# A change to a kernel

A Trainium2 kernel in raw Bass. Each change is traced through the code before it is run; then its result is given, and at the end why.

## The inputs

From the reference program:

~~~python
D_MODEL = 1024
BATCH = 1
SEQ = 1024
DEPTH = 1
DEC_BATCH = 8
DEC_SEQ = 1
PAST_LEN = 1024
PAGE_SIZE = 128
HEAD_DIM = 64
H_FOX = 6
H_SB = 6
FOX_W = H_FOX * HEAD_DIM
SB_W = H_SB * HEAD_DIM
D_LRU = D_MODEL - FOX_W - SB_W
LRU_BLOCKS = 4
LRU_BW = D_LRU // LRU_BLOCKS
LRU_C = 8.0
LRU_CONV = 4
D_FF = 2816
FFN_CONV = 3
Q_BLOCK = 128
DN_ALPHA = (2 * DEPTH) ** 0.25
DN_BETA = (8 * DEPTH) ** -0.25
LN_EPS = 1e-5
FGATE_BIAS = 3.0
IN_SIZES = (FOX_W, FOX_W, FOX_W, H_FOX, SB_W, SB_W, SB_W, D_LRU, D_LRU)
IN_SCALES = (1.0, 1.0, DN_BETA, 1.0, 1.0, 1.0, DN_BETA, 1.0, 1.0)
IN_SPLITS = tuple(int(v) for v in np.cumsum(IN_SIZES)[:-1])
kernel_name = "hybrid_fox_sb_rglru_step"
~~~

The reference program's inputs, by name, type and shape:

~~~text
x_prompt: float32 [1, 1024, 1024]
x_sample: float32 [8, 1, 1024]
cache_fox_k: float32 [1, 80, 128, 6, 64]
cache_fox_v: float32 [1, 80, 128, 6, 64]
cache_fox_logf: float32 [1, 80, 128, 6]
cache_sb_k: float32 [1, 80, 128, 6, 64]
cache_sb_v: float32 [1, 80, 128, 6, 64]
state_lru_h: float32 [1, 8, 256]
state_lru_conv: float32 [1, 8, 3, 256]
state_ffn_conv: float32 [1, 8, 2, 2816]
page_table: int32 [8, 8]
c_prompt: float32 [1, 1024]
c_sample: float32 [8, 1024]
w_ada: float32 [1, 1024, 6144]
b_ada: float32 [1, 6144]
w_in: float32 [1, 1024, 2822]
b_fgate: float32 [1, 6]
w_lru_conv: float32 [1, 4, 256]
b_lru_conv: float32 [1, 256]
w_rgate: float32 [1, 4, 64, 64]
b_rgate: float32 [1, 256]
w_igate: float32 [1, 4, 64, 64]
b_igate: float32 [1, 256]
lru_lambda: float32 [1, 256]
w_out: float32 [1, 1024, 1024]
ln1_g: float32 [1, 1024]
ln1_b: float32 [1, 1024]
w_up: float32 [1, 1024, 5632]
w_ffn_conv: float32 [1, 3, 2816]
b_ffn_conv: float32 [1, 2816]
w_down: float32 [1, 2816, 1024]
ln2_g: float32 [1, 1024]
ln2_b: float32 [1, 1024]
~~~

## The kernel

This version passes the check below. Parts that the changes do not touch are left out, as marked.

~~~python
import concourse.bass as bass
from concourse import mybir
from concourse.alu_op_type import AluOpType as ALU
from contextlib import ExitStack
F32 = mybir.dt.float32
F32R = mybir.dt.float32r
I32 = mybir.dt.int32
ACT = mybir.ActivationFunctionType
AX = mybir.AxisListType
ds = bass.ds
P = 128
def hybrid_step(nc, i, o):
    SEQ, D = i["x_prompt"].shape[1:]
    NB = i["x_sample"].shape[0]
# ... lines 15 to 17 left out
    KT = D // P
    TT = SEQ // P
    HD = i["cache_fox_k"].shape[4]
    H = i["cache_fox_k"].shape[3]
    W = H * HD
    WT = W // P
    DL = i["state_lru_h"].shape[2]
    LT = DL // P
    DFF = i["w_down"].shape[1]
    FT = DFF // P
    NPG = i["page_table"].shape[1]
    NPOOL = i["cache_fox_k"].shape[1]
    NC = NB + 1
# ... lines 31 to 34 left out
    assert CH * NCH == TOK and CH % 2 == 0
    w_in = i["w_in"][0].rearrange("(k p) n -> p k n", p=P)
    w_ada = i["w_ada"][0].rearrange("(k p) n -> p k n", p=P)
    with ExitStack() as ctx:
        def sb(name, shape, dt=F32):
            return ctx.enter_context(nc.sbuf_tensor(name, shape, dt))
        def sem(name):
            return ctx.enter_context(nc.semaphore(name))
        def sems(name, n):
            return [sem(f"{name}{k}") for k in range(n)]
        f_scr = nc.dram_tensor("f_scr", [2, H, SEQ], F32).ap()
        sq_scr = nc.dram_tensor("sq_scr", [NB, 2 * W], F32).ap()
        ps = ctx.enter_context(nc.psum_tensor("ps", [P, 8, 512], F32))
        psA, psB, psT = ps[:, 0:3], ps[:, 3:6], ps[:, 6:8]
        proj_ps = (psA, psB)
# ... lines 50 to 58 stand in the diff
        NVB = 4 * FT
        NVC = NB * 3 * LT + NB * LT
        NVD = NB * 2 * FT
        vecT = sb("vecT", [P, NVA + NVB + NVC + NVD])
        w_raw = sb("w_raw", [P, 4, KT, P])
        w_hi = sb("w_hi", [P, 2, KT, P], F32R)
        w_lo = sb("w_lo", [P, 2, KT, P], F32R)
        misc = sb("misc", [P, TOK])
        ada_rows = misc[:, 0:1024].rearrange("c (a n) -> c a n", a=2)
        ones = sb("ones", [P, 1])
        sel = sb("sel", [P, NC])
        ln_st = sb("ln_st", [P, 2, 16])
        stA = ExitStack()
        def sbA(name, shape, dt=F32):
            return stA.enter_context(nc.sbuf_tensor(name, shape, dt))
        table = sbA("table", [1, NB * NPG], I32)
# ... lines 75 to 77 left out
        stV = ExitStack()
        vec_rows = stV.enter_context(nc.sbuf_tensor("vec_rows", [P, 6, P], F32))
        cT = stV.enter_context(nc.sbuf_tensor("cT", [P, KT, 32], F32))
        stV.close()
# ... lines 82 to 86 left out
        st = ExitStack()
        x_rows = st.enter_context(nc.sbuf_tensor("x_rows", [P, TT, D], F32))
        st.close()
        st7 = ExitStack()
        def sb7(name, shape, dt=F32):
            return st7.enter_context(nc.sbuf_tensor(name, shape, dt))
        r_t = sb7("r_t", [P, LT, TOK])
# ... lines 94 to 120 left out
        xs_rows = xrT[0:NB, 1, 0:D]
        h_full = xgT[:, :, 0:512]
# ... lines 123 to 125 left out
        w_ada1 = st8a.enter_context(nc.sbuf_tensor("w_ada1", [P, 2, KT, 512], F32))
# ... lines 127 to 156 left out
        at = (WT + 1) * R48
# ... lines 158 to 172 left out
        A_SLH = A_SLC + NB * 3 * LT
        A_SFC = NVA + NVB + NVC
        resT = sb("resT", [P, KT, TOK])
        st8 = ExitStack()
        def sb8(name, shape, dt=F32):
            return st8.enter_context(nc.sbuf_tensor(name, shape, dt))
        wo_hi = sb8("wo_hi", [P, KT - 2, KT, P], F32R)
        wo_lo = sb8("wo_lo", [P, KT - 2, KT, P], F32R)
        x_hat = sb8("x_hat", [P, 3, D])
        xs_hat = sb8("xs_hat", [NB, 2, D])
# ... lines 183 to 186 left out
        st8.close()
        GMAX = 6
        GROUPS = []
        while sum(GROUPS) < FT:
            left = -(-(FT - sum(GROUPS)) // GMAX)
            GROUPS.append(-(-(FT - sum(GROUPS)) // left))
        st9 = ExitStack()
        def sb9(name, shape, dt=F32):
            return st9.enter_context(nc.sbuf_tensor(name, shape, dt))
# ... lines 196 to 199 left out
        u_g = sb9("u_g", [P, TOK])
        ffn_cols = sb9("ffn_cols", [P, FT, 2 + NB])
        g_tmp = sb9("g_tmp", [P, NB])
        ffn_2 = sb9("ffn_2", [2 + NB, 2, 8, P])
        st9.close()
        ln2g, ln2b = u_a[:, 0:D], u_c[:, 0:D]
        ffn_rows = (ffn_2[:, 0], ffn_2[:, 1], misc[0:2 + NB, 0:8 * P].rearrange("r (f p) -> r f p", p=P))
        y_tile = (u_g[:, 0:D], w_raw[:, 2].rearrange("p k n -> p (k n)"), w_raw[:, 3].rearrange("p k n -> p (k n)"))
# ... lines 208 to 221 stand in the diff
        s_aev = sem("s_aev")
        s_one = sem("s_one")
        s_xt = sem("s_xt")
        s_hf = sem("s_hf")
        s_hhi = sem("s_hhi")
        s_hlo = sem("s_hlo")
        s_hs = sem("s_hs")
        s_wl = sems("s_wl", 2)
        s_whi = sem("s_whi")
        s_wlo = sem("s_wlo")
        s_pm = sem("s_pm")
# ... lines 233 to 237 left out
        s_kl = sems("s_kl", 2)
        s_ql = sems("s_ql", 2)
# ... lines 240 to 244 left out
        s_tab = sem("s_tab")
# ... lines 246 to 255 left out
        s_vl = sems("s_vl", 2 * NPG)
        d_v = sem("d_v")
        d_ac = sem("d_ac")
        g_wl = sems("g_wl", 2)
# ... lines 260 to 262 left out
        g_ev = sems("g_ev", 2)
        o_pm = sem("o_pm")
        o_ev = sem("o_ev")
        n_x = sems("n_x", 2)
# ... lines 267 to 287 left out
        y_s = sems("y_s", 3)
# ... lines 289 to 322 left out
        PRE = NCH * PHASES[0]
# ... lines 324 to 349 left out
        def halves(u):
            t, qb, c = UNITS[u]
            if qb < 4:
                at = 2 * qb % 8
                return at, at + 1
            at = (8 + 4 * (qb - 4)) % 8
# ... lines 356 to 362 left out
        at = PRE
# ... lines 364 to 378 left out
        order = [("k", 0)]
# ... lines 380 to 396 left out
        def dense_bank(u):
            return (psA[:, 2], psB[:, 2])[u % 2] if u < PRE else ps_dense
        def score_bank(u):
            return ps[:, u % 2 * 2:u % 2 * 2 + 2]
        ADA_AFTER = {1: 0, 3: 1, 5: 2, 7: 3, 9: 4, 11: 5, 13: 6, 14: 7}
# ... lines 402 to 404 left out
        R_CONV = 7 * LT + 1
        R_LOGA = R_CONV + 4 + LT
        R_ONE = R_LOGA + 3
        R_COLS = R_ONE + 2 + LT + 2 + 1
# ... lines 409 to 413 left out
        def y_bank(n):
            return (psT[:, 0:2], psB[:, 1:3])[n % 2]
        SPANS = [(0, 3 * P), (5 * P, TOK), (3 * P, 5 * P)]
        TILES = [(0, 1, 2), (5, 6, 7, TT), (3, 4)]
        ORDER = [tt for tiles in TILES for tt in tiles]
        AT = {tt: n for n, tt in enumerate(ORDER)}
        SAMPLED = 1
        D_AT = 3 * KT
        H2_AT = [(), (), (), (), (), (0, 1, 2), (3, 4, 5), (6, 7)]
        def tok_cols(tt):
            return slice(tt * P, tt * P + P) if tt < TT else slice(SEQ, TOK)
        def mm_bank(m):
            return (psA, psB)[m % 2][:, 0]
# ... lines 427 to 434 stand in the diff
        pools = (i["cache_fox_k"][0].rearrange("n t h d -> n t (h d)"),
                 i["cache_sb_k"][0].rearrange("n t h d -> n t (h d)"))
        ALPHA = 2.0 ** 0.25
        EPS = 1e-5
        NF = [sum(GROUPS[:k]) for k in range(len(GROUPS) + 1)]
        G_UP0 = [KT + 2 * NF[k] + KT * k for k in range(len(GROUPS))]
        G_DN0 = [KT + 2 * NF[k + 1] + KT * k for k in range(len(GROUPS))]
# ... lines 442 to 445 left out
        xs_rows_d = i["x_sample"].rearrange("b t d -> (b t) d")
        vpools = (i["cache_fox_v"][0].rearrange("n t h d -> n t (h d)"),
                  i["cache_sb_v"][0].rearrange("n t h d -> n t (h d)"))
        y_rows_d = o["y_prompt"][0].rearrange("(t p) d -> p t d", p=P)
        def v_pages(engine, b, kind):
            for p in range(NPG):
                page = engine.value_load(table[0:1, ds(b * NPG + p, 1)], min_val=0, max_val=NPOOL - 1)
                engine.wait_ge(d_v, 2 * NPG * b + NPG * kind + p + 1)
# ... lines 454 to 501 stand in the diff
                w_load(n)
            for k, n in enumerate((4, None, 5, None, 6, 7)):
                ada_load(ADA1 + 2 + k, k % 2, ADA1 + 1 + k)
                if n:
                    w_load(n)
            sp.dma_start(bfg[:], i["b_fgate"].rearrange("a h -> h a")).then_inc(s_c, 16)
            def f_load(t):
                for par in range(2):
                    r0 = 64 * par + 32 * (t % 2)
                    src = f_scr[:, 2 * t + par]
                    sp.dma_start(f_rq[r0:r0 + 2].bitcast(F32), src).then_inc(s_fl, 16)
                    sp.dma_start(f_rk[r0 + 2:r0 + 4].bitcast(F32), src).then_inc(s_fl, 16)
# ... lines 514 to 521 left out
            sp.dma_start(o["p_fox_logf"][0, 0].rearrange("(t p) h -> p t h", p=P), lg_out[:, 0:TT]).then_inc(s_lo_, 16)
            sp.dma_start(o["s_fox_logf"][0, :, 0], lg_out[0:NB, TT]).then_inc(s_lo_, 16)
            sp.wait_ge(s_tab, 16)
            def pages(b, kind, j):
                r = NB * kind + b
                sp.wait_ge(s_km, 2 * r + 2)
                row = sq_scr[ds(b, 1), kind * W:kind * W + W].to_broadcast([P, W])
                sp.dma_start(q_row[:, j], row).then_inc(s_ql[j], 16)
                for half in range(2):
                    sp.wait_ge(s_kfree, 2 * r + half + 1)
                    for x in range(NPG // 2):
                        p = NPG // 2 * half + x
                        page = sp.value_load(table[0:1, ds(b * NPG + p, 1)], min_val=0, max_val=NPOOL - 1)
                        if kind == 0:
                            sp.dma_start(lf_pages[:, p, ds(b, 1), :].rearrange("p a h -> p (a h)"),
                                         i["cache_fox_logf"][0][ds(page, 1)].rearrange("a t h -> (a t) h")).then_inc(s_lf, 16)
                        sp.dma_start(k_page[:, half, x], pools[kind][ds(page, 1)].rearrange("a t w -> (a t) w")).then_inc(s_kl[half], 16)
# ... lines 539 to 549 left out
            sp.dma_start(o["s_lru_conv"][0, :, 0:2], i["state_lru_conv"][0, :, 1:3]).then_inc(s_cc, 16)
            sp.dma_start(o["s_ffn_conv"][0, :, 0:1], i["state_ffn_conv"][0, :, 1:2]).then_inc(s_cc, 16)
            def g_load(m, slot, src, nk=KT):
                sp.wait_ge(g_ws, m + 1)
                sp.dma_start(w_raw[:, slot, 0:nk], src).then_inc(g_wl[slot], 16)
            sp.wait_ge(s_wlo, NIN)
# ... lines 556 to 589 left out
            sp.wait_ge(u_l, FT)
            sp.dma_start(ln2g[:], i["ln2_g"].to_broadcast([P, D])).then_inc(y_b, 16)
            sp.dma_start(ln2b[:], i["ln2_b"].to_broadcast([P, D])).then_inc(y_b, 16)
            for c in range(3):
                nf = min(8, FT - 8 * c)
                sp.wait_ge(y_f, 2 * c + 2)
                src, cols = ffn_rows[c][:, 0:nf], slice(8 * c * P, (8 * c + nf) * P)
                sp.dma_start(o["p_ffn_conv"][0, 0, :, cols].rearrange("r (f p) -> r f p", p=P), src[0:2]).then_inc(y_fs, 16)
                sp.dma_start(o["s_ffn_conv"][0, :, 1, cols].rearrange("r (f p) -> r f p", p=P), src[2:2 + NB]).then_inc(y_fs, 16)
# ... lines 599 to 613 left out
        def _(pool):
            nc.gpsimd.memset(ident[:], 0.0).then_inc(s_idz, 1)
# ... lines 616 to 654 left out
            for n, tt in enumerate(ORDER):
                rows = P if tt < TT else NB
                pool.wait_ge(y_g, n + 1)
                nc.gpsimd.tensor_tensor(y_tile[n % 3][0:rows], y_tile[n % 3][0:rows], ln2b[0:rows], ALU.add).then_inc(y_o, 1)
        @block.vector
        def _(dve):
# ... lines 661 to 664 left out
            nc.vector.scalar_tensor_tensor(out=c_rows, in0=c_rows, scalar=1.0, in1=c_half,
                                           op0=ALU.add, op1=ALU.mult).then_inc(s_csil, 1)
            dve.wait_ge(s_const, 2)
            for half in range(2):
                for e in range(2):
                    rows, full = slice(64 * half, 64 * half + 64), slice(64 * e, 64 * e + 64)
                    nc.vector.tensor_copy(sel2[rows, e], ident[full])
                    nc.vector.tensor_copy(mk[rows, :, e], mask_f[full])
            dve.wait_ge(s_vt, 1)
            nc.vector.tensor_reduce(sel[:], ident[:].rearrange("p (j c) -> p c j", c=32)[:, 0:NC], AX.X, ALU.add)
            nc.vector.memset(cT[:, :, NC:32], 0.0)
            nc.vector.tensor_copy(cT[:, :, 0:NC], psT[:, 0, 0:KT * NC].rearrange("p (k c) -> p k c", c=NC)).then_inc(s_vte, 1)
            dve.wait_ge(s_vt, 2)
            nc.vector.tensor_copy(vecT[:, 0:NVA + NVB + NVC], psT[:, 1, 0:NVA + NVB + NVC]).then_inc(s_vte, 1)
            nc.vector.tensor_copy(vecT[:, A_SFC:A_SFC + NVD], psT[:, 0, 0:NVD]).then_inc(s_vte, 1)
            dve.wait_ge(s_vte, 3)
            def mod_evict(n, chunk, bank):
                dve.wait_ge(s_atr, n + 1)
# ... lines 683 to 692 stand in the diff
                dve.wait_ge(s_wl[slot], 16 * (n // 2 + 1))
                if n >= 2:
                    dve.wait_ge(s_pm, NCH * (n - 1))
                V.tensor_copy(w_hi[:, slot, :, 0:cols], w_raw[:, slot, :, 0:cols]).then_inc(s_whi, 1)
# ... lines 697 to 714 stand in the diff
            dve.wait_ge(s_hs, 2)
            nc.vector.tensor_copy(acts_hi[:, :, SEQ:TOK], hs_full[:]).then_inc(s_hs, 1)
            dve.wait_ge(s_hs, 3)
            nc.vector.tensor_tensor(acts_lo[:, :, SEQ:TOK], hs_full[:], acts_hi[:, :, SEQ:TOK].bitcast(F32), ALU.subtract).then_inc(s_hs, 1)
            def reduce(r):
                kind, b, half = r // (2 * NB), r // 2 % NB, r % 2
                dve.wait_ge(s_km, r + 5)
                V.tensor_reduce(scores[:, kind, NPG // 2 * half:NPG // 2 * half + NPG // 2, b],
                                k_page[:, half].rearrange("p a (h d) -> p a h d", d=HD), AX.X, ALU.add).then_inc(s_kfree, 1)
            def step(ins):
                ins.then_inc(s_fc, 1)
            def gates_logit():
                dve.wait_ge(s_c, 48)
                dve.wait_ge(s_pe, NCH * 4)
                step(V.tensor_scalar(lgT, lgT, bfg[:, 0:1], -1.0, ALU.add, ALU.mult))
                dve.wait_ge(s_fc, 1)
                step(V.tensor_scalar(fg_e, lgT, BIG, None, ALU.min))
            def gates_sum():
# ... lines 733 to 738 left out
                step(V.tensor_tensor_scan(fcum, ones[0:H].to_broadcast([H, SEQ]), lgT[:, 0:SEQ], 0.0, ALU.mult, ALU.add))
# ... lines 740 to 743 left out
            def mod_more(k):
                mod_evict(ADA1 + k, ADA1 + k, psT[:, 1, 0:4 * NC])
# ... lines 746 to 761 left out
            dve.wait_ge(s_aev, ADA_N)
            V.tensor_scalar(modT[:, 4 * KT:5 * KT], modT[:, 4 * KT:5 * KT], 1.0, None, ALU.add).then_inc(s_one, 1)
            dve.wait_ge(s_fp, 1)
            V.tensor_copy(lg_out[:, 0:TT], ps_val[:, 0:TT * H].rearrange("p (t h) -> p t h", h=H))
            V.tensor_copy(lg_out[0:NB, TT], ps_val[0:NB, TT * H:TT * H + H]).then_inc(s_fp, 1)
# ... lines 767 to 811 left out
            dve.wait_ge(s_pm, NCH * NIN)
# ... lines 813 to 894 left out
            def v_units(t):
                for i4 in range(NB // 2):
                    for kind in range(2):
# ... lines 898 to 901 left out
                        V.scalar_tensor_tensor(out=d_acc[:, kind], in0=V_BANKS[2 * i4 + kind][0:R48, 0:W], scalar=d_grp[:, b:b + 1],
                                               in1=d_acc[:, kind], op0=ALU.mult, op1=ALU.add).then_inc(d_ac, 1)
# ... lines 904 to 930 left out
            def split_into(m, slot, round_, hi, lo, nk=KT):
                dve.wait_ge(g_wl[slot], 16 * round_)
                V.tensor_copy(hi, w_raw[:, slot, 0:nk]).then_inc(g_wh, 1)
                dve.wait_ge(g_wh, m + 1)
                V.tensor_tensor(lo, w_raw[:, slot, 0:nk], hi.bitcast(F32), ALU.subtract).then_inc(g_ws, 1)
# ... lines 936 to 963 left out
            V.tensor_tensor(ln_f[:, 1], ln_f[:, 1], modT[:, 3 * KT:4 * KT, 0], ALU.add).then_inc(n_k, 1)
            def norm_rows(n, rows, src, sem_, sq, inc0):
# ... lines 966 to 972 left out
                V.tensor_scalar(st[:, 14:15], st[:, 13:14], EPS, None, ALU.add).then_inc(sem_, 1)
# ... lines 974 to 982 left out
            def sample_gates():
                dve.wait_ge(o_ev, (SAMPLED + 1) * KT)
                V.tensor_tensor(resT[:, :, SEQ:TOK], resT[:, :, SEQ:TOK], modT[:, 2 * KT:3 * KT, 1:NC], ALU.mult).then_inc(n_s, 1)
            def norm_tile(n, tt):
                if tt < TT:
                    dve.wait_ge(n_x[n % 2], 16 * (sum(1 for x in ORDER[:n] if x < TT and AT[x] % 2 == n % 2) + 1))
# ... lines 989 to 993 left out
                src = y_bank(n)[0:rows].rearrange("p a n -> p (a n)")
                V.scalar_tensor_tensor(out=x, in0=x, scalar=ALPHA, in1=src, op0=ALU.mult, op1=ALU.add).then_inc(n_r, 1)
# ... lines 996 to 998 left out
                if tt < TT:
                    dst, c = x_hat[:, tt - SPANS[[c for c in range(3) if tt in TILES[c]][0]][0] // P], [c for c in range(3) if tt in TILES[c]][0]
                    if c:
                        dve.wait_ge(n_b, KT * c)
                else:
                    dst = xs_hat[:, 1]
                V.tensor_scalar(dst, x, st[:, 12:13], st[:, 15:16], ALU.subtract, ALU.mult).then_inc(n_r, 1)
# ... lines 1006 to 1023 left out
            V.tensor_tensor(hs2[:, 0], hs2[:, 0], over_b(vecT[:, A_L1B:A_L1B + KT]), ALU.add).then_inc(n_s, 1)
            dve.wait_ge(n_s, 1 + 2)
            V.tensor_scalar(resT[:, :, SEQ:TOK], hs2[:, 0], ALPHA, None, ALU.mult)
            V.tensor_tensor(hs2[:, 1], hs2[:, 0], modT[:, k1, 1:NC], ALU.mult).then_inc(n_s, 1)
            dve.wait_ge(n_s, 1 + 3)
            V.tensor_tensor(hs2[:, 1], hs2[:, 1], modT[:, 3 * KT:4 * KT, 1:NC], ALU.add).then_inc(n_s, 1)
# ... lines 1030 to 1034 left out
            sfc = vecT[:, A_SFC:A_SFC + NVD].rearrange("p (b k f) -> p b k f", k=2, f=FT)
            def wc(n, F):
                return vecT[:, ds(A_WFC + n * FT + F, 1)]
            def conv(k, F):
                dve.wait_ge(g_ev[0], KT // 2 * (k + 1) + F + 2)
                V.tensor_scalar(u_c[:], u_a[:], wc(2, F), vecT[:, ds(A_BFC + F, 1)], ALU.mult, ALU.add).then_inc(u_d, 1)
                dve.wait_ge(u_d, 3 * F + 1)
                for n in (1, 0):
                    d = 2 - n
                    V.scalar_tensor_tensor(out=u_c[:, d:SEQ], in0=u_a[:, 0:SEQ - d], scalar=wc(n, F), in1=u_c[:, d:SEQ], op0=ALU.mult, op1=ALU.add)
                    V.scalar_tensor_tensor(out=u_c[:, SEQ:TOK], in0=sfc[:, :, n, ds(F, 1)].rearrange("p b a -> p (b a)"), scalar=wc(n, F),
                                           in1=u_c[:, SEQ:TOK], op0=ALU.mult, op1=ALU.add).then_inc(u_d, 1)
                    if n == 1:
                        dve.wait_ge(u_d, 3 * F + 2)
            def gated(k, f, F):
                dve.wait_ge(u_g_, F + 1)
                dve.wait_ge(g_pm, G_UP0[k] + 2 * f + 4)
                V.tensor_tensor(u_g[:].rearrange("p (c n) -> p c n", c=NCH), u_g[:].rearrange("p (c n) -> p c n", c=NCH),
                                psB[:, :, 0:CH], ALU.mult).then_inc(g_ev[1], 1)
                dve.wait_ge(g_ev[1], KT // 2 * (k + 1) + F + 2)
                V.tensor_copy(g_hi[:, ds(f, 1)], u_g[:].rearrange("p (a n) -> p a n", a=1)).then_inc(u_h, 1)
                dve.wait_ge(u_h, F + 1)
                V.tensor_tensor(g_lo[:, ds(f, 1)], u_g[:].rearrange("p (a n) -> p a n", a=1), g_hi[:, ds(f, 1)].bitcast(F32), ALU.subtract).then_inc(u_l, 1)
# ... lines 1058 to 1066 left out
            def down(k, t, last):
                for j in range(2):
# ... lines 1069 to 1083 left out
                    V.tensor_tensor(acc[:, SEQ:TOK], acc[:, SEQ:TOK], g_tmp[:], ALU.add).then_inc(u_s, 1)
# ... lines 1085 to 1100 left out
            def down_add(c, m):
# ... lines 1102 to 1107 left out
                if c == SAMPLED:
                    V.tensor_tensor(g_tmp[:], mm_bank(m)[:, SEQ - a:TOK - a], modT[:, 5 * KT + m, 1:NC], ALU.mult).then_inc(o_ev, 1)
                    dve.wait_ge(o_ev, D_AT + n + 1)
                    V.tensor_tensor(resT[:, m, SEQ:TOK], resT[:, m, SEQ:TOK], g_tmp[:], ALU.add).then_inc(u_s, 1)
# ... lines 1112 to 1114 left out
            def norm2(n):
                rows = P if ORDER[n] < TT else NB
# ... lines 1117 to 1121 left out
            def scale2(n):
                rows = P if ORDER[n] < TT else NB
# ... lines 1124 to 1134 left out
            for c in range(1, 4):
                at = [AT[tt] for tt in TILES[c - 1]]
                for m in range(KT):
                    if c < 3:
                        down_add(c, m)
                        n = (m - 1) // 2
                        if m % 2 == 1 and n < len(at):
                            norm2(at[n])
                            if n >= 1:
                                scale2(at[n - 1])
                    elif m < len(at):
                        norm2(at[m])
                        if m >= 1:
                            scale2(at[m - 1])
# ... lines 1149 to 1154 stand in the diff
                act.wait_ge(s_amm, n + 1)
# ... lines 1156 to 1172 stand in the diff
            smps = [o[k][0].rearrange("b t h d -> (b t) (h d)") for k in ("s_fox_k", "s_sb_k", "s_fox_v", "s_sb_v")]
            def evict(u):
                n, c = divmod(u, NCH)
                kind, x = IN_TILES[n]
                a, b = c * CH, min(c * CH + CH, SEQ)
                bank = dense_bank(u)
                act.wait_ge(s_pm, u + 1)
                if c == 0:
# ... lines 1181 to 1195 left out
                else:
                    if c == NCH - 1:
                        A.activation(smpT[:, smp_at(kind, x)], bank[:, b - a:CH], ACT.Copy)
                    if kind == "q":
                        last = A.activation(qT[:, x, a:b], bank[:, 0:b - a], ACT.Identity, scale=SCALE)
# ... lines 1201 to 1208 left out
            def to_tokens(kind, x):
# ... lines 1210 to 1215 left out
                slot = 1 if (kind, x) == ("k", 0) else x % 2
# ... lines 1217 to 1220 left out
                A.activation(tok[:, slot].rearrange("p (a t) n -> p a (t n)", a=2), psT, ACT.Copy).then_inc(t_e, 1)
                act.wait_ge(t_e, n + 1)
                act.dma_start(toks[kind, x // WT][:, :, x % WT * P:x % WT * P + P], tok[:, slot]).then_inc(s_so, 16)
                stored += 1
            def take_turned(u):
# ... lines 1226 to 1229 left out
                A.activation(pt[:, u % 2, :, 0:n], psT[:, :, 0:n], ACT.Copy).then_inc(t_e, 1)
# ... lines 1231 to 1237 left out
            def odds(u):
# ... lines 1239 to 1250 left out
                at = SEQ - nk + 512 * c
                A.activation(stick[:, x % 2 * 2:x % 2 * 2 + 2, at:at + n], score_bank(u)[:, :, 0:n], ACT.Sigmoid, scale=-1.0).then_inc(b_z, 1)
# ... lines 1253 to 1256 left out
            def w_load(n):
                act.wait_ge(s_wlo, n - 1)
                act.dma_start(w_raw[:, n % 2], w_in[:, :, in_col(n):in_col(n) + P]).then_inc(s_wl[n % 2], 16)
            for u in range(PRE):
# ... lines 1261 to 1264 left out
                if u == NCH * 3:
                    act.wait_ge(s_vt, 4)
                    query_rows(0, ps_val, s_te, 1)
                if u == NCH * 4 - 1:
# ... lines 1269 to 1272 left out
                    A.activation(fg_e, fg_e, ACT.Ln, bias=1.0).then_inc(s_fa, 1)
# ... lines 1274 to 1276 left out
            for g in range(NU + V_LAG):
# ... lines 1278 to 1289 left out
                if g == UP + 2:
                    act.wait_ge(f_s, UP)
                    for par in range(2):
                        src = f_scr[:, 2 * (WT - 1) + par]
                        act.dma_start(f_rq[64 * par:64 * par + 2].bitcast(F32), src).then_inc(s_fl, 16)
                        act.dma_start(f_rk[64 * par + 2:64 * par + 4].bitcast(F32), src).then_inc(s_fl, 16)
# ... lines 1296 to 1299 left out
            act.wait_ge(s_vt, 5)
            A.activation(smp_out[:].rearrange("p (t j) n -> p t (j n)", j=4), psA[0:NB], ACT.Copy).then_inc(s_te, 1)
# ... lines 1302 to 1306 left out
            A.activation(d_f[:], d_f[:], ACT.Exp, bias=d_small[:, 0:1], accum_out=d_small[:, 1:2]).then_inc(d_a, 1)
# ... lines 1308 to 1310 left out
            A.activation(d_e[:], d_e[:], ACT.Ln, bias=1.0).then_inc(d_a, 1)
# ... lines 1312 to 1316 left out
            A.activation(r_c[:, 3], r_c[:, 3], ACT.Ln, bias=1.0).then_inc(r_s, 1)
            act.wait_ge(r_d, R_CONV)
            for g in range(2):
                for t in range(LT):
                    act.wait_ge(r_p, 2 * g + t + 1)
                    A.activation((r_t, r_i)[g][:, t].rearrange("p (c n) -> p c n", c=NCH), proj_ps[t][:, :, 0:CH], ACT.Tanh,
                                 bias=r_c[:, g, t:t + 1], scale=0.5).then_inc(r_s, 1)
# ... lines 1324 to 1331 left out
            def gate_evict(c, m):
# ... lines 1333 to 1337 left out
                A.activation(resT[:, m, a:b], mm_bank(m)[:, 0:b - a], ACT.Identity, scale=modT[:, 2 * KT + m, 0:1]).then_inc(o_ev, 1)
# ... lines 1339 to 1343 left out
            def h2_evict(c, f):
# ... lines 1345 to 1351 left out
                A.activation(h2_full[:, n % 2, 0:b - a], bank, ACT.Identity, bias=ln_f[:, 1, f:f + 1], scale=ln_f[:, 0, f:f + 1]).then_inc(n_h, 1)
# ... lines 1353 to 1356 left out
            for c in range(1, 4):
                at = [AT[tt] for tt in TILES[c - 1]]
                for m in range(KT):
                    if c < 3:
                        gate_evict(c, m)
                    if 2 <= m < 2 + len(at):
                        root1(at[m - 2])
# ... lines 1364 to 1366 left out
            for k, gs in enumerate(GROUPS):
                with act.Fori(0, gs) as f:
# ... lines 1369 to 1371 left out
                    A.activation(ffn_cols[:, ds(F, 1)].rearrange("p a n -> p (a n)"), psA[:, 2, CH - NB - 2:CH], ACT.Copy)
                    A.activation(u_a[:].rearrange("p (c n) -> p c n", c=NCH), psA[:, :, 0:CH], ACT.Copy).then_inc(g_ev[0], 1)
# ... lines 1374 to 1376 left out
            for c in range(3):
                nf = min(8, FT - 8 * c)
                act.wait_ge(y_f, 2 * c + 1)
                A.activation(ffn_rows[c][:, 0:nf].rearrange("r f n -> r (f n)"), psA[0:2 + NB, 1:3].rearrange("p a n -> p (a n)")[:, 0:nf * P],
                             ACT.Copy).then_inc(y_f, 1)
            for n, tt in enumerate(ORDER):
                rows = P if tt < TT else NB
                roots(n, rows, y_d, y_q, 5 * n + 3)
                if n >= 3:
                    act.wait_ge(y_s[n % 3], 16 * (n // 3))
                act.wait_ge(y_d, 5 * n + 5)
                A.activation(y_tile[n % 3][0:rows], y_bank(n)[0:rows].rearrange("p a n -> p (a n)"), ACT.Identity,
                             bias=ln_st[0:rows, n % 2, 14:15], scale=ln_st[0:rows, n % 2, 15:16]).then_inc(y_n, 1)
        @block.tensor
        def _(pe):
            pe.wait_ge(s_ident, 1)
            pe.wait_ge(s_csil, 2)
# ... lines 1394 to 1409 stand in the diff
                    last = nc.tensor.matmul(dst[g], cT[:, k], w[:, k], start=k < 4, stop=k >= KT - 4)
                last.then_inc(s_amm, 1)
            def ada_turn(slot, dst):
# ... lines 1413 to 1444 stand in the diff
                if u >= PRE:
                    pe.wait_ge(s_pe, u)
# ... lines 1447 to 1457 stand in the diff
                ada(w_ada1[:, slot], psT[:, 0])
                pe.wait_ge(s_arow, n + 1)
                pe.wait_ge(s_aev, n)
                ada_turn(slot, psT[:, 1])
            def query_rows(kind, bank):
                for t in range(WT):
                    last = nc.tensor.transpose(bank[0:NB, t * P:(t + 1) * P], smpT[:, 2 * t + kind], ident[:])
# ... lines 1465 to 1468 left out
            def to_tokens(kind, x):
                turn_free(TURN[kind, x])
                pe.wait_ge(s_pe, NCH * (tile_no(*((kind, x) if kind != "s" else ("q", NP2 - 1))) + 1))
                if kind == "s":
                    query_rows(1, psT[:, 0]).then_inc(t_m, 1)
                    return
                src = kT[:, x % 2] if kind == "k" else vT
                for q in range(TT):
                    last = nc.tensor.transpose(psT[:, q // 4, q % 4 * P:q % 4 * P + P], src[:, q * P:(q + 1) * P], ident[:])
                last.then_inc(t_m, 1)
            def scores_of(u):
# ... lines 1480 to 1489 left out
                rows, keys = slice(qb * P, qb * P + P), slice(512 * c, 512 * c + n)
# ... lines 1491 to 1500 left out
                if diag:
                    at = qb % 4 * P
                    for e in range(2):
                        for hd in range(2):
                            r = slice(HD * hd, HD * hd + HD)
                            last = nc.tensor.matmul(bank[:, hd, at:at + P], sel2[r, e], mk[r, 0 if fox else 1, e], start=False, stop=e == 1)
                last.then_inc(f_s, 1)
            def turn(u):
# ... lines 1509 to 1511 left out
                else:
                    pe.wait_ge(b_wa, step_of(u) - WT * TT + 1)
                    pe.wait_ge(b_wb, step_of(u) - WT * TT + 1)
                turn_free(TURN["u", u])
                for hd in range(2):
                    for b in range(width(u) // P):
                        last = nc.tensor.transpose(psT[:, hd, b * P:b * P + P], pr[:, halves(u)[hd], b * P:b * P + P], ident[:])
                last.then_inc(t_m, 1)
            def values(u):
# ... lines 1521 to 1526 left out
                        pe.wait_ge(v_e, 2 * t + qb // 4)
                    else:
                        pe.wait_ge(s_fp, 2)
                for b in range(width(u) // P):
                    kb = 4 * c + b
                    for hd in range(2):
                        r = slice(HD * hd, HD * hd + HD)
# ... lines 1534 to 1553 stand in the diff
                if u == NCH * 5 - 1:
                    pe.wait_ge(s_te, 1)
                    pe.wait_ge(s_fc, 4)
                    for q in range(TT):
                        nc.tensor.transpose(ps_val[:, q * H:(q + 1) * H], lgT[:, q * P:(q + 1) * P], ident[0:H, 0:H])
                    nc.tensor.transpose(ps_val[0:NB, TT * H:TT * H + H], lgT[:, SEQ:TOK], ident[0:H, 0:H]).then_inc(s_fp, 1)
                if u == NCH * 5 + 1:
                    pe.wait_ge(s_arow, ADA_N)
                    pe.wait_ge(s_aev, ADA_N)
                    to_tokens("k", 0)
            pe.wait_ge(s_pe, PRE)
            for g in range(NU + V_LAG):
# ... lines 1566 to 1571 left out
                for u in SLOT_DENSE.get(g, ()):
                    dense(u)
# ... lines 1574 to 1576 left out
            for t in range(WT):
                for j in range(4):
                    last = nc.tensor.transpose(psA[0:NB, t, j * P:(j + 1) * P], smpT[:, 2 * WT + 4 * t + j], ident[:])
            last.then_inc(s_vt, 1)
# ... lines 1581 to 1587 left out
            for p in range(NPG):
                dst = slice(p % 4 * P, p % 4 * P + P)
# ... lines 1590 to 1596 left out
            nc.tensor.matmul(psA[0:R48, 2, 1:2], d_spread[:].rearrange("p b h -> p (b h)"), ones[0:H], start=True, stop=True).then_inc(d_t, 1)
# ... lines 1598 to 1600 left out
            nc.tensor.matmul(psA[0:NB, 2, 0:R48], d_grp[:], d_diag[:], start=True, stop=True).then_inc(d_t, 1)
# ... lines 1602 to 1606 left out
            nc.tensor.matmul(psT[0:R48, 1, 0:W], d_self[:], smp_out[:, 2:4 * WT:4], start=True, stop=True).then_inc(d_t, 1)
# ... lines 1608 to 1631 left out
            for kind in range(2):
                for v in range(WT):
                    at = (kind * WT + v) * R48
# ... lines 1635 to 1660 left out
            def to_rows(n, src):
                cols, dst = tok_cols(ORDER[n]), y_bank(n)
# ... lines 1663 to 1692 left out
            for c in range(1, 4):
                at = [AT[tt] for tt in TILES[c - 1]]
# ... lines 1695 to 1705 left out
            pe.wait_ge(n_r, 6 * (AT[TT] + 1))
# ... lines 1707 to 1727 left out
            def down_project(c, m):
# ... lines 1729 to 1731 left out
                if n < 2:
                    pe.wait_ge(g_ev[n], KT // 2 * len(GROUPS) + FT + 1)
                    pe.wait_ge(u_l, FT)
# ... lines 1735 to 1752 left out
            for c in range(1, 4):
                at = [AT[tt] for tt in TILES[c - 1]]
# ... lines 1755 to 1792 left out
~~~

## The check

Each version is built for the chip and then run in the instruction-level simulator with its race detector on. The run must end, and the outputs must be finite and agree with the reference within bounds. A version can fail by a data race, a semaphore race, a deadlock, NaN or inf, wrong values, a read of memory that it has not written, or a refusal by the build. The simulator fills memory that was never written with NaN and refuses most reads of bytes that still belong to an earlier tile. The race detector takes semaphore waits and drains, with what follows from them, as order. Queue order serves between TensorE's matmuls and transposes, except in the row-tile case below; on another engine it does not order a compute instruction's write after an earlier compute instruction's read, whatever the distance. It also counts as data races, when nothing orders them, two engines on one PSUM bank and 32-partition quadrant, reads included; two matmuls from different row tiles of one tiling mode into one bank and quadrant; and two Pool instructions in which different Q7 cores both read or both write the same 16 partitions, the cores being counted from each operand's start partition. A wait on an engine's compute instruction covers its earlier compute instructions. Most reads of SBUF or PSUM bytes last written under another tensor's name are refused, padding included.

## Change 1, to the kernel above

~~~diff
--- before.py
+++ after.py
@@ -50,9 +50,6 @@
         ps_val, ps_dense = psB[:, 1], psB[:, 2]
         ident = sb("ident", [P, P])
         acts_hi = sb("acts_hi", [P, KT, TOK], F32R)
-        st0 = ExitStack()
-        w_ada_early = st0.enter_context(nc.sbuf_tensor("w_ada_early", [P, 2, KT, 512], F32))
-        st0.close()
         acts_lo = sb("acts_lo", [P, KT, TOK], F32R)
         modT = sb("modT", [P, 6 * KT, NC])
         NVA = 6 * KT + 4 * LT + 4 * LT + 2 * KT
@@ -208,14 +205,14 @@
         wd_hi, wd_lo = acts_hi[:, :, 0:D], acts_lo[:, :, 0:D]
         s_c = sem("s_c")
         s_small = sem("s_small")
-        s_x = sems("s_x", 2)
+        s_x = sems("s_x", 3)
         s_idz = sem("s_idz")
         s_ident = sem("s_ident")
         s_csil = sem("s_csil")
         s_ctanh = sem("s_ctanh")
         s_vt = sem("s_vt")
         s_vte = sem("s_vte")
-        s_al = sems("s_al", 4)
+        s_al = sems("s_al", 2)
         s_amm = sem("s_amm")
         s_arow = sem("s_arow")
         s_atr = sem("s_atr")
@@ -427,8 +424,11 @@
         def h2_bank(n):
             return psA[:, 1 + n % 2]
         V_BANKS = [psA[:, 0], psA[:, 1], psA[:, 2], psB[:, 0], psB[:, 1], psB[:, 2], psT[:, 0], psT[:, 1]]
+        def chunk_of(n):
+            return KT // 2 * (n // KT) + n % (KT // 2), n // (KT // 2) % 2
         block = ctx.enter_context(nc.Block())
         ADA1 = 2 * KT * P // 512
+        ADA_COL = [0, 2, 1, 3, *range(4, 6 * KT * P // 512)]
         ADA_N = 6 * KT * P // 512
         assert ADA1 == 4 and ADA_N == ADA1 + 2 * WT + 2
         NSMALL = 16
@@ -454,48 +454,28 @@
                 engine.dma_start(v_page[:, kind, p], vpools[kind][ds(page, 1)].rearrange("a t w -> (a t) w")).then_inc(s_vl[NPG * kind + p], 16)
         @block.sync
         def _(sp):
-            small = 0
-            def load(dst, src):
-                nonlocal small
-                small += 16
-                sp.dma_start(dst, src).then_inc(s_small, 16)
             sp.dma_start(c_rows[0:1], i["c_prompt"]).then_inc(s_c, 16)
             sp.dma_start(c_rows[1:NC], i["c_sample"]).then_inc(s_c, 16)
             for n in range(2):
-                sp.dma_start(w_ada1[:, n], w_ada[:, :, n * 512:n * 512 + 512]).then_inc(s_al[n], 16)
-            at = 0
-            for name in ("b_ada", "w_lru_conv", "b_lru_conv", "b_rgate", "b_igate", "lru_lambda", "ln1_g", "ln1_b"):
-                src = i[name]
-                if len(src.shape) == 3:
-                    src = src.rearrange("a b c -> a (b c)")
-                src = src.rearrange("a (r p) -> (a r) p", p=P)
-                load(vec_rows[at:at + src.shape[0], 0], src)
-                at += src.shape[0]
-            load(vec_rows[0:3 * FT, 1], i["w_ffn_conv"].rearrange("a k (f p) -> (a k f) p", p=P))
-            load(vec_rows[3 * FT:4 * FT, 1], i["b_ffn_conv"].rearrange("a (f p) -> (a f) p", p=P))
-            load(vec_rows[0:NB * 3 * LT, 2], i["state_lru_conv"].rearrange("a b k (f p) -> (a b k f) p", p=P))
-            load(vec_rows[NB * 3 * LT:NVC, 2], i["state_lru_h"].rearrange("a b (f p) -> (a b f) p", p=P))
-            sfc = i["state_ffn_conv"].rearrange("a b k (f p) -> (a b k f) p", p=P)
-            for n in range(3):
-                r = min(P, NVD - n * P)
-                load(vec_rows[0:r, 3 + n], sfc[n * P:n * P + r])
-            load(xs_rows, i["x_sample"].rearrange("b t d -> (b t) d"))
-            sp.dma_start(table[:], i["page_table"].rearrange("b n -> (b n)").rearrange("(a n) -> a n", a=1)).then_inc(s_tab, 16)
-            assert small == 16 * NSMALL
-            for n in range(2, ADA1):
-                sp.dma_start(w_ada_early[:, n - 2], w_ada[:, :, n * 512:n * 512 + 512]).then_inc(s_al[n], 16)
+                sp.dma_start(w_ada1[:, n], w_ada[:, :, ADA_COL[n] * 512:ADA_COL[n] * 512 + 512]).then_inc(s_al[n], 16)
             xv = i["x_prompt"][0].rearrange("(t p) d -> p t d", p=P)
             def ada_load(n, slot, free):
                 sp.wait_ge(s_amm, free)
-                sp.dma_start(w_ada1[:, slot], w_ada[:, :, ds(n * 512, 512)]).then_inc(s_al[slot], 16)
+                sp.dma_start(w_ada1[:, slot], w_ada[:, :, ds(ADA_COL[n] * 512, 512)]).then_inc(s_al[slot], 16)
             def w_load(n):
                 if n >= 2:
                     sp.wait_ge(s_wlo, n - 1)
                 cols = H if IN_TILES[n][0] == "f" else P
                 sp.dma_start(w_raw[:, n % 2, :, 0:cols], w_in[:, :, in_col(n):in_col(n) + cols]).then_inc(s_wl[n % 2], 16)
+            sp.dma_start(x_rows[:, :, 0:D // 2], xv[:, :, 0:D // 2]).then_inc(s_x[0], 16)
+            for n in range(2, ADA1):
+                ada_load(n, n % 2, n - 1)
+            w_load(0)
             for h in range(2):
-                sp.dma_start(x_rows[:, h * TT // 2:(h + 1) * TT // 2], xv[:, h * TT // 2:(h + 1) * TT // 2]).then_inc(s_x[h], 16)
-                w_load(h)
+                t = slice(h * TT // 2, (h + 1) * TT // 2)
+                sp.dma_start(x_rows[:, t, D // 2:D], xv[:, t, D // 2:D]).then_inc(s_x[1 + h], 16)
+            w_load(1)
+            sp.dma_start(table[:], i["page_table"].rearrange("b n -> (b n)").rearrange("(a n) -> a n", a=1)).then_inc(s_tab, 16)
             for j in range(2):
                 ada_load(ADA1 + j, j, j + 1)
             for n in (2, 3):
@@ -683,10 +663,12 @@
                 rows = bank.rearrange("p (k c) -> p k c", c=NC)
                 nc.vector.tensor_tensor(modT[:, ds(4 * chunk, 4)], rows, vecT[:, ds(4 * chunk, 4)].rearrange("p (k c) -> p k c", c=1).to_broadcast([P, 4, NC]),
                                         ALU.add).then_inc(s_aev, 1)
-            for n in range(ADA1):
-                mod_evict(n, n, psB[:, n % 2, 0:4 * NC])
-            dve.wait_ge(s_aev, ADA1)
-            nc.vector.tensor_scalar(modT[:, KT:2 * KT], modT[:, KT:2 * KT], 1.0, None, ALU.add).then_inc(s_one, 1)
+            def mod_pair(fh):
+                for n in range(2 * fh, 2 * fh + 2):
+                    mod_evict(n, ADA_COL[n], psT[:, 1, 0:4 * NC] if fh else psB[:, n % 2, 0:4 * NC])
+                dve.wait_ge(s_aev, 2 * fh + 2)
+                k = slice(KT + KT // 2 * fh, KT + KT // 2 * (fh + 1))
+                nc.vector.tensor_scalar(modT[:, k], modT[:, k], 1.0, None, ALU.add).then_inc(s_one, 1)
             V = nc.vector
             def split(n):
                 slot, cols = n % 2, H if IN_TILES[n][0] == "f" else P
@@ -697,18 +679,19 @@
                 dve.wait_ge(s_whi, n + 1)
                 V.tensor_tensor(w_lo[:, slot, :, 0:cols], w_raw[:, slot, :, 0:cols], w_hi[:, slot, :, 0:cols].bitcast(F32),
                                 ALU.subtract).then_inc(s_wlo, 1)
-            for h in range(2):
-                if h == 1:
+            for fh in range(2):
+                if fh == 1:
                     split(0)
-                for f in range(KT):
-                    n = h * KT + f
+                mod_pair(fh)
+                for n in range(KT * fh, KT * fh + KT):
+                    f, h = chunk_of(n)
                     dve.wait_ge(s_hf, n + 1)
                     nc.vector.tensor_copy(acts_hi[:, f, h * 512:h * 512 + 512], h_full[:, n % 2]).then_inc(s_hhi, 1)
                     dve.wait_ge(s_hhi, n + 1)
                     nc.vector.tensor_tensor(acts_lo[:, f, h * 512:h * 512 + 512], h_full[:, n % 2],
                                             acts_hi[:, f, h * 512:h * 512 + 512].bitcast(F32), ALU.subtract).then_inc(s_hlo, 1)
             dve.wait_ge(s_vt, 3)
-            dve.wait_ge(s_one, 1)
+            dve.wait_ge(s_one, 2)
             nc.vector.tensor_tensor(hs_full[:], psB[:, 2, 0:KT * NB].rearrange("p (k b) -> p k b", b=NB), modT[:, KT:2 * KT, 1:NC], ALU.mult).then_inc(s_hs, 1)
             dve.wait_ge(s_hs, 1)
             nc.vector.tensor_tensor(hs_full[:], hs_full[:], modT[:, 0:KT, 1:NC], ALU.add).then_inc(s_hs, 1)
@@ -1149,6 +1132,29 @@
                 scale2(at[-1])
         @block.scalar
         def _(act):
+            small = 0
+            def load(dst, src):
+                nonlocal small
+                small += 16
+                act.dma_start(dst, src).then_inc(s_small, 16)
+            at = 0
+            for name in ("b_ada", "w_lru_conv", "b_lru_conv", "b_rgate", "b_igate", "lru_lambda", "ln1_g", "ln1_b"):
+                src = i[name]
+                if len(src.shape) == 3:
+                    src = src.rearrange("a b c -> a (b c)")
+                src = src.rearrange("a (r p) -> (a r) p", p=P)
+                load(vec_rows[at:at + src.shape[0], 0], src)
+                at += src.shape[0]
+            load(vec_rows[0:3 * FT, 1], i["w_ffn_conv"].rearrange("a k (f p) -> (a k f) p", p=P))
+            load(vec_rows[3 * FT:4 * FT, 1], i["b_ffn_conv"].rearrange("a (f p) -> (a f) p", p=P))
+            load(vec_rows[0:NB * 3 * LT, 2], i["state_lru_conv"].rearrange("a b k (f p) -> (a b k f) p", p=P))
+            load(vec_rows[NB * 3 * LT:NVC, 2], i["state_lru_h"].rearrange("a b (f p) -> (a b f) p", p=P))
+            sfc = i["state_ffn_conv"].rearrange("a b k (f p) -> (a b k f) p", p=P)
+            for n in range(3):
+                r = min(P, NVD - n * P)
+                load(vec_rows[0:r, 3 + n], sfc[n * P:n * P + r])
+            load(xs_rows, i["x_sample"].rearrange("b t d -> (b t) d"))
+            assert small == 16 * NSMALL
             act.wait_ge(s_csil, 1)
             nc.scalar.activation(c_rows, c_half, ACT.Tanh).then_inc(s_ctanh, 1)
             def mod_rows(n, slot, bank, reused=True):
@@ -1156,17 +1162,19 @@
                 if reused:
                     act.wait_ge(s_atr, n - 1)
                 nc.scalar.activation(ada_rows[:, slot], bank, ACT.Copy).then_inc(s_arow, 1)
-            for n in range(ADA1):
-                mod_rows(n, n % 2, psA[:, n % 2], reused=n >= 2)
-            act.wait_ge(s_one, 1)
-            for h in range(2):
-                for f in range(KT):
-                    n = h * KT + f
-                    act.wait_ge(s_xt, n + 1)
-                    if n >= 2:
-                        act.wait_ge(s_hlo, n - 1)
-                    nc.scalar.activation(h_full[:, n % 2], proj_ps[n % 2][:, n // 2 % 2], ACT.Identity,
-                                         bias=modT[:, f, 0:1], scale=modT[:, KT + f, 0:1]).then_inc(s_hf, 1)
+            def modulate(n):
+                f, h = chunk_of(n)
+                act.wait_ge(s_xt, n + 1)
+                if n >= 2:
+                    act.wait_ge(s_hlo, n - 1)
+                nc.scalar.activation(h_full[:, n % 2], proj_ps[n % 2][:, n // 2 % 2], ACT.Identity,
+                                     bias=modT[:, f, 0:1], scale=modT[:, KT + f, 0:1]).then_inc(s_hf, 1)
+            for fh in range(2):
+                for n in range(2 * fh, 2 * fh + 2):
+                    mod_rows(n, n % 2, psT[:, 0] if fh else psA[:, n % 2], reused=n >= 2)
+                act.wait_ge(s_one, fh + 1)
+                for n in range(KT * fh, KT * fh + KT):
+                    modulate(n)
             A = nc.scalar
             toks = {k: o[n][0].rearrange("a (t p) h d -> p (a t) (h d)", p=P)
                     for k, n in ((("k", 0), "p_fox_k"), (("k", 1), "p_sb_k"), (("v", 0), "p_fox_v"), (("v", 1), "p_sb_v"))}
@@ -1394,16 +1402,6 @@
             for k in range(KT):
                 last = nc.tensor.transpose(psT[:, 0, k * NC:(k + 1) * NC], c_rows[:, k * P:(k + 1) * P], ident[0:NC, 0:NC])
             last.then_inc(s_vt, 1)
-            pe.wait_ge(s_small, 16 * NSMALL)
-            pe.wait_ge(s_vte, 1)
-            at = 0
-            for n, r in enumerate((NVA, NVB, NVC)):
-                nc.tensor.transpose(psT[:, 1, at:at + r], vec_rows[0:r, n], ident[0:r, 0:r])
-                at += r
-            for n in range(3):
-                r = min(P, NVD - n * P)
-                last = nc.tensor.transpose(psT[:, 0, n * P:n * P + r], vec_rows[0:r, 3 + n], ident[0:r, 0:r])
-            last.then_inc(s_vt, 1)
             def ada(w, dst):
                 for k in range(KT):
                     g = slice(k % 4 * 32, k % 4 * 32 + 32)
@@ -1413,32 +1411,59 @@
                 for m in range(4):
                     last = nc.tensor.matmul(dst[:, m * NC:(m + 1) * NC], ada_rows[:, slot, m * P:(m + 1) * P], sel[:], start=True, stop=True)
                 last.then_inc(s_atr, 1)
-            for n in range(ADA1 + 1):
-                if n < ADA1:
-                    pe.wait_ge(s_al[n], 16)
-                    if n >= 2:
-                        pe.wait_ge(s_arow, n - 1)
-                    ada(w_ada1[:, n] if n < 2 else w_ada_early[:, n - 2], psA[:, n % 2])
-                if n >= 1:
-                    if n >= 3:
-                        pe.wait_ge(s_aev, n - 2)
-                    pe.wait_ge(s_arow, n)
-                    ada_turn((n - 1) % 2, psB[:, (n - 1) % 2])
+            def x_turn(n):
+                f, h = chunk_of(n)
+                if n % KT == 0:
+                    pe.wait_ge(s_x[n // KT], 16)
+                if n == KT + KT // 2:
+                    pe.wait_ge(s_x[2], 16)
+                if n >= 4:
+                    pe.wait_ge(s_hf, n - 3)
+                for q in range(TT // 2):
+                    last = nc.tensor.transpose(proj_ps[n % 2][:, n // 2 % 2, q * P:(q + 1) * P],
+                                               x_rows[:, h * TT // 2 + q, f * P:(f + 1) * P], ident[:])
+                last.then_inc(s_xt, 1)
+            def ada_next(n):
+                pe.wait_ge(s_al[n % 2], 32)
+                pe.wait_ge(s_arow, n)
+                ada(w_ada1[:, n % 2], psT[:, 0])
+            def ada_next_turn(n):
+                pe.wait_ge(s_arow, n + 1)
+                pe.wait_ge(s_aev, n)
+                ada_turn(n % 2, psT[:, 1])
+            pe.wait_ge(s_vte, 1)
+            pe.wait_ge(s_al[0], 16)
+            ada(w_ada1[:, 0], psA[:, 0])
+            pe.wait_ge(s_small, 16 * NSMALL)
+            at = 0
+            for n, r in enumerate((NVA, NVB, NVC)):
+                nc.tensor.transpose(psT[:, 1, at:at + r], vec_rows[0:r, n], ident[0:r, 0:r])
+                at += r
+            for n in range(3):
+                r = min(P, NVD - n * P)
+                last = nc.tensor.transpose(psT[:, 0, n * P:n * P + r], vec_rows[0:r, 3 + n], ident[0:r, 0:r])
+            last.then_inc(s_vt, 1)
+            pe.wait_ge(s_al[1], 16)
+            ada(w_ada1[:, 1], psA[:, 1])
+            for n in range(2):
+                pe.wait_ge(s_arow, n + 1)
+                ada_turn(n, psB[:, n])
             for k in range(KT):
                 last = nc.tensor.transpose(psB[:, 2, k * NB:(k + 1) * NB], xs_rows[:, k * P:(k + 1) * P], ident[0:NB, 0:NB])
             last.then_inc(s_vt, 1)
-            pe.wait_ge(s_aev, ADA1)
-            for h in range(2):
-                pe.wait_ge(s_x[h], 16)
-                for f in range(KT):
-                    n = h * KT + f
-                    if n >= 4:
-                        pe.wait_ge(s_hf, n - 3)
-                    for q in range(TT // 2):
-                        last = nc.tensor.transpose(proj_ps[n % 2][:, n // 2 % 2, q * P:(q + 1) * P],
-                                                   x_rows[:, h * TT // 2 + q, f * P:(f + 1) * P], ident[:])
-                    last.then_inc(s_xt, 1)
-            def dense(u):
+            pe.wait_ge(s_aev, 2)
+            for n in range(6):
+                x_turn(n)
+            pe.wait_ge(s_vte, 3)
+            ada_next(2)
+            for n in range(6, KT):
+                x_turn(n)
+            ada_next_turn(2)
+            ada_next(3)
+            ada_next_turn(3)
+            for n in range(KT, KT + 4):
+                x_turn(n)
+            def dense(u, ks=range(KT), ready=None):
                 n, c = divmod(u, NCH)
                 cols = H if IN_TILES[n][0] == "f" else P
                 pe.wait_ge(s_wlo, n + 1)
@@ -1447,11 +1472,14 @@
                 elif u >= 2:
                     pe.wait_ge(s_pe, u - 1)
                 bank = dense_bank(u)
-                for k in range(KT):
+                for k in ks:
+                    if ready is not None:
+                        pe.wait_ge(s_hlo, ready[k])
                     for w, a in ((w_hi, acts_hi), (w_hi, acts_lo), (w_lo, acts_hi)):
                         last = nc.tensor.matmul(bank[0:cols, 0:CH], w[:, n % 2, k, 0:cols], a[:, k, c * CH:(c + 1) * CH],
                                                 start=k == 0 and w is w_hi and a is acts_hi, stop=k == KT - 1 and w is w_lo)
-                last.then_inc(s_pm, 1)
+                if ks[-1] == KT - 1:
+                    last.then_inc(s_pm, 1)
             def ada_more(n, slot, round_):
                 pe.wait_ge(s_al[slot], 16 * round_)
                 pe.wait_ge(s_arow, n)
@@ -1534,20 +1562,22 @@
                         last = nc.tensor.matmul(ps_val[r, qb % 4 * P:qb % 4 * P + P], tok[:, t % 2, kb, r], pt[:, u % 2, hd, b * P:b * P + P],
                                                 start=kb == 0, stop=kb == qb)
                 last.then_inc(v_m, 1)
-            pe.wait_ge(s_wlo, 1)
-            pe.wait_ge(s_hf, 2 * KT)
+            first_half = [KT * (k // 4) + k % 4 + 1 for k in range(KT)]
+            dense(0, range(4), first_half)
+            for k in range(4, KT):
+                x_turn(KT + k)
+                dense(0, range(k, k + 1), first_half)
             for u in range(PRE):
-                if u == 0:
-                    pe.wait_ge(s_hlo, KT)
                 if u == 1:
-                    pe.wait_ge(s_hlo, 2 * KT)
                     pe.wait_ge(s_hs, 1)
+                    dense(1, ready=[h + 4 for h in first_half])
                 if u == 2:
                     pe.wait_ge(s_hs, 4)
-                dense(u)
+                if u >= 2:
+                    dense(u)
                 if u in ADA_AFTER:
                     n = ADA1 + ADA_AFTER[u]
-                    ada_more(n, n % 2, ADA_AFTER[u] // 2 + 2)
+                    ada_more(n, n % 2, ADA_AFTER[u] // 2 + 3)
                 if u == NCH * 3:
                     pe.wait_ge(s_pe, NCH * 3)
                     query_rows(0, ps_val).then_inc(s_vt, 1)
~~~

### Trace

1. The hunks in order.
- Allocation: `w_ada_early` (an alias over `acts_lo`) is dropped.
- Semaphores: `s_x` grows from 2 to 3; `s_al` shrinks from 4 to 2.
- Helpers: `chunk_of(n)` and `ADA_COL = [0, 2, 1, 3, 4, ...]` are added.
- SP queue: small loads leave; weight chunks 2 and 3 go through `ada_load` into `w_ada1`; `x_rows` is split by feature half; `table` moves later.
- Vector: `mod_pair(fh)` replaces one eviction loop; `s_one` reaches 2; the split order follows `chunk_of`.
- Scalar: it takes the small loads; `modulate` runs per half; chunks 2 and 3 are read from `psT[:, 0]`.
- Tensor: `x_turn`, `ada_next` and `ada_next_turn` are added, and the front is reordered.
- `dense` takes `ks` and `ready`; the `ada_more` round becomes `ADA_AFTER[u] // 2 + 3`.

2. `chunk_of`, with KT = 8: n = 0..3 gives (0..3, 0); n = 4..7 gives (0..3, 1); n = 8..11 gives (4..7, 0); n = 12..15 gives (4..7, 1). `ADA_COL` places column blocks 0 and 2 first. Block 0 is shift rows 0..3 and block 2 is scale rows 8..11, so `mod_pair(0)` adds 1 to `modT[:, 8:12]`, and the second pair fills 4..7 and 12..15. `modulate` for f = 0..3 needs exactly the first pair. The indices agree.

3. The `x_rows` loads: `s_x[0]` covers all tokens of columns 0..511, read by n = 0..7. At n = 8 the wait is `s_x[1]` (tokens 0..511), and at n = 12 it is `s_x[2]`. Each semaphore has one DMA, and every byte is written before its turn.

4. The small loads: sixteen DMAs on `s_small` are met only by the full 256, awaited by Tensor before the `vec_rows` transposes; `xs_rows` comes under the same wait. The last three transposes write `psT[:, 0]`, after `s_vte` >= 1 shows the `cT` copy done. This closes.

5. PSUM use. `ada(0)` and `ada(1)` write banks 0 and 1 of `psA`, and turns 0 and 1 write banks 0 and 1 of `psB`. `x_turn(0)` follows `s_aev` >= 2, which Vector reaches only after Scalar read both `psA` banks and Vector read both `psB` banks. `ada_next(2)` follows `s_vte` >= 3, so both `psT` banks have been copied out. Turn 2 waits for `s_arow` >= 3 and `s_aev` >= 2; `ada_next(3)` again waits for `s_arow` >= 3, so `psT[:, 0]` has been read; turn 3 waits for `s_aev` >= 3. No two engines meet there unordered.

6. Can the new order deadlock? Tensor issues x turns 0..7 with `s_hf` waits up to 4. Scalar modulates 0..7 with `s_hlo` waits up to 6, which Vector supplies in its first half loop. Scalar then reads chunk 2 for `s_arow` = 3, and Tensor turns it. Vector goes through `split(0)`, which needs only `s_wl[0]` from `w_load(0)`, and then evicts chunks 2 and 3. `x_turn(12)` needs `s_hf` >= 9, and Scalar's modulate 8 needs `s_one` >= 2 and x turn 8, both already issued. No cycle appears.

7. `dense(0)`: `first_half` is 1..4 for k = 0..3 and 9..12 for k = 4..7. Its columns are 0..343, inside half 0. `dense(1)` covers 344..687 and adds 4 to each count: 5..8 and 13..16. That covers both halves. `dense(0)` accumulates in `psA[:, 2]`, while the interleaved x turns use banks 0 and 1 of `psA` and `psB`, so its bits are not cleared; the zero region is one bank by the Trainium skill's page "PSUM — Partial Sum Buffer". `dense(1)` uses `psB[:, 2]` only after `s_hs` >= 1, when the sample rows have been read.

8. `s_al` on slot 0: chunk 0 brings 16, chunk 2 brings 32, chunk 4 brings 48, chunk 6 brings 64. `ada_more` for chunk 4 is called with round 0 // 2 + 3 = 3, so it waits for 48. The consumer counts fit the sequence of loads.

9. Who frees each slot? `sp.wait_ge(s_amm, free)` stands before each refill, and `s_amm` is n + 1 once `ada(n)` has ended. Chunk 2 into slot 0 has free = n - 1 = 1, after `ada(0)`; chunk 3 into slot 1 has free = 2. Both are right. The later loop, `ada_load(ADA1 + 2 + k, k % 2, ADA1 + 1 + k)`, loads chunk 6 at `s_amm` >= 5, after `ada(4)`, which is also right.

10. Between them stands the unchanged line `for j in range(2): ada_load(ADA1 + j, j, j + 1)`. Chunk 4 goes to `w_ada1[:, 0]` at `s_amm` >= 1, and chunk 5 to `w_ada1[:, 1]` at `s_amm` >= 2. In the old code chunks 2 and 3 sat in `w_ada_early`, so the last readers of slots 0 and 1 were `ada(0)` and `ada(1)`. Now the last readers are `ada(2)` and `ada(3)`, whose ends are `s_amm` = 3 and 4. Does another SP wait supply that order? Between chunk 2's load and chunk 4's stand the chunk 3 load (wait for `s_amm` >= 2), `w_load(0)`, two `x_rows` loads, `w_load(1)` and `table`. For n < 2 `w_load` has no wait, and the others have none. SP therefore knows only `s_amm` >= 2.

11. Consequence at slot 0: chunk 2's DMA has not been awaited by SP when chunk 4's DMA is issued into the same `w_ada1[:, 0]`. The Trainium skill's page "DMA: Bandwidth & Descriptors" says that two DMAs on one queue are not ordered without the completion semaphore. That gives an unordered write against a write. Tensor's read in `ada_next(2)`, which first waits for `s_vte` >= 3 and x turns 0..5, is also unordered against chunk 4's write. Slot 1 is alike for chunks 3 and 5.

12. The same pair also touches the semaphore: both DMAs add 16 to `s_al[0]`, so the wait for 32 can be met by shares of both. The Trainium skill warns of two in-flight DMAs sharing one semaphore. This is a second face of the missing order; the overlapping bytes are written before a completion increment can land.

13. Forecast: the unordered writes into `w_ada1` exist on every schedule, since no wait on SP names `s_amm` >= 3. If the data came through, values would be at risk from chunk 4 replacing chunk 2, but the detector meets the overlapping accesses sooner. A data race is expected first, with a semaphore race on `s_al` as the near alternative.

Verdict before the run: it fails with a data race (chance of passing: 4 in 100).

### Result

The version failed with a data race.

~~~text
RaceCondition: Single-core race (core 0)
WRITE(w_ada1) without proper synchronization with prior op WRITE(w_ada1) that updates s_al0 to 32, but this WRITE only waited on s_al0 >= 16. Both are SDMA packets (numbered per (queue, engine) ring, over the whole run, in the order their producers registered them): prior is packets on HWDGE queue of SP (qSPDynamicHW) engines 0,1,2,3,4,5,6,7,8,9,10,11,12,13,14,15 (#5 on engine 0); current is packets on HWDGE queue of SP (qSPDynamicHW) engines 0,1,2,3,4,5,6,7,8,9,10,11,12,13,14,15 (#12 on engine 0): same ring (engine 0), but no packet from #5 up to (not including) #12 carries DMB or WB, and a b [cut]
Prior Instruction I-58 :  SP DMACopy wait:S[s_amm]>=1 out=[dt.float32@w_ada1_set:[[8192, 128], [512, 8], [1, 512]]] in=[dt.float32@in_w_ada_set+512:[[6144, 128], [786432, 8], [1, 512]]] queue=qSPDynamicHW mode=Copy oob_is_err=True cce_op=AluOpType.bypass single_packet=False ant_dge_precooked=True  update:S[s_al0]+=16
Current Instruction I-67 :  SP DMACopy wait:S[s_amm]>=1 out=[dt.float32@w_ada1_set:[[8192, 128], [512, 8], [1, 512]]] in=[dt.float32@in_w_ada_set+2048:[[6144, 128], [786432, 8], [1, 512]]] queue=qSPDynamicHW mode=Copy oob_is_err=True cce_op=AluOpType.bypass single_packet=False ant_dge_precooked=True  update:S[s_al0]+=16
~~~

## Trying a fix

Steps 10 and 11 found it. `I-58` is chunk 2's load, `I-67` chunk 4's (source offset 2048), both into slot 0 at `s_amm` >= 1, with only `s_al0` >= 16 established. `j + 1` kept naming `ada(0)` and `ada(1)`; the slots' last readers are now `ada(2)` and `ada(3)`.

~~~diff
--- before.py
+++ after.py
@@ -478,5 +478,5 @@
             sp.dma_start(table[:], i["page_table"].rearrange("b n -> (b n)").rearrange("(a n) -> a n", a=1)).then_inc(s_tab, 16)
             for j in range(2):
-                ada_load(ADA1 + j, j, j + 1)
+                ada_load(ADA1 + j, j, j + 3)
             for n in (2, 3):
                 w_load(n)
~~~

With `s_amm` >= 3 and 4, chunks 4 and 5 start only after Tensor awaited `s_al` >= 32 and read chunks 2 and 3. That orders both the bytes and the semaphore increments. SP now stops there until `ada(3)` ends, but the loads that `ada(2)`, `ada(3)` and `split(0)` need stand earlier, so no cycle appears. Chunk 6 already waits for `ada(4)`. A fault hidden behind this one, perhaps in left-out aliases, is the remaining risk. Chance of passing: 87 in 100.

The patched version passed the check.

The run shows that the counts 3 and 4 suffice: the check passes and no hidden fault showed, though the patched version was not run on a chip. The patch cures the fault with no more order than needed: each refill waits for the last reader of its slot. The change stays whole; a start of chunks 4 and 5 before those reads is given up, which is not safe once the slots are shared, and the SP loads that stand behind them wait too.

## Why change 1 failed

The rule: a DMA issued by SP that writes bytes which an earlier DMA issued by SP writes is unordered against it, even on one queue, without a wait, direct or through another engine, that covers the first one's completion. Before the change, the loads of chunks 4 and 5 were safe at `j + 1`, because chunks 2 and 3 stood in `w_ada_early`. A chip could give wrong values: chunk 4 may overwrite chunk 2 before or while Tensor reads it (not run).

The trace in hindsight. Steps 9 to 11 decided it: refill waits 1 and 2 against required 3 and 4.

Step 12: "the overlapping bytes are written before a completion increment can land" is false: one engine's share may complete and increment while another still writes. The same step's semaphore doubt, 32 met by shares of two DMAs, is removed in the patched version too, since chunk 4 then waits for `ada(2)`, which follows Tensor's wait for 32.

To carry over. When loads are redirected into slots that a later, unchanged loop refills, recompute that loop's free counts from the new last reader of each slot.
